# A change to a kernel

A Trainium2 kernel in Tile. Each change is traced through the code before it is run; then its result is given, and at the end why.

## The inputs

From the reference program:

~~~python
D_MODEL = 1024
BATCH = 1
SEQ = 256
DEPTH = 1
HEAD_DIM_A = 64
N_HEADS_A = 8
WIDTH_A = N_HEADS_A * HEAD_DIM_A
DILATED_BRANCHES = ((128, 1), (512, 4), (2048, 16))
N_HEADS_B = 8
QK_NOPE_DIM = 64
QK_ROPE_DIM = 32
V_HEAD_DIM = 64
QK_HEAD_DIM_B = QK_NOPE_DIM + QK_ROPE_DIM
Q_LORA_RANK = 768
KV_LORA_RANK = 256
WIDTH_B = N_HEADS_B * V_HEAD_DIM
ROPE_THETA = 10000.0
MIX_WIDTH = WIDTH_A + WIDTH_B
D_FF = 4 * D_MODEL
REL_BUCKETS = 32
REL_MAX_DIST = 2048
Q_BLOCK = 128
EPS = 1e-6
IN_SPLITS = (WIDTH_A, WIDTH_A, WIDTH_A, Q_LORA_RANK, KV_LORA_RANK, QK_ROPE_DIM)
IN_WIDTH = sum(IN_SPLITS)
kernel_name = "hybrid_dilated_mla_sqrelu_layer"
_drawn_inputs = setup_inputs
def setup_inputs(seed: int = 0) -> dict:
    key = jax.random.key(seed)
    ks = jax.random.split(key, 20)
    f32 = jnp.float32
    def nrm(k, shape, fan_in):
        return jax.random.normal(k, shape, f32) * (fan_in ** -0.5)
    def gain(k, n):
        return 1.0 + 0.05 * jax.random.normal(k, (n,), f32)
    x = jax.random.normal(ks[0], (BATCH, SEQ, D_MODEL), f32)
    offset = jax.random.randint(ks[1], (BATCH, 1), 0, 1024, dtype=jnp.int32)
    positions = jnp.arange(SEQ, dtype=jnp.int32)[None, :] + offset
    return {
        "x": x,
        "positions": positions,
        "norm_mix_g": gain(ks[2], D_MODEL),
        "w_in": nrm(ks[3], (D_MODEL, IN_WIDTH), D_MODEL),
        "qnorm_a_g": gain(ks[4], HEAD_DIM_A),
        "knorm_a_g": gain(ks[5], HEAD_DIM_A),
        "rel_bias": 0.5 * jax.random.normal(ks[6], (REL_BUCKETS, N_HEADS_A), f32),
        "cq_norm_g": gain(ks[7], Q_LORA_RANK),
        "ckv_norm_g": gain(ks[8], KV_LORA_RANK),
        "w_uq": nrm(ks[9], (Q_LORA_RANK, N_HEADS_B * QK_HEAD_DIM_B), Q_LORA_RANK),
        "w_ukv": nrm(ks[10], (KV_LORA_RANK, N_HEADS_B * (QK_NOPE_DIM + V_HEAD_DIM)), KV_LORA_RANK),
        "qnorm_b_g": gain(ks[11], QK_HEAD_DIM_B),
        "knorm_b_g": gain(ks[12], QK_HEAD_DIM_B),
        "w_o": nrm(ks[13], (MIX_WIDTH, D_MODEL), MIX_WIDTH),
        "norm_ffn_g": gain(ks[14], D_MODEL),
        "w_ff1": nrm(ks[15], (D_MODEL, D_FF), D_MODEL),
        "w_ff2": nrm(ks[16], (D_FF, D_MODEL), D_FF),
    }
def setup_inputs(seed=0):
    import zlib
    import numpy as np
    out = dict(_drawn_inputs(seed))
    spreads = {}
    factors = {'norm_mix_g': 3.032,
     'qnorm_a_g': 7.914,
     'knorm_a_g': 6.996,
     'cq_norm_g': 8.0,
     'ckv_norm_g': 5.904,
     'qnorm_b_g': 8.0,
     'knorm_b_g': 8.0,
     'norm_ffn_g': 3.917}
    for name, (base, spread) in spreads.items():
        noise = np.random.default_rng([zlib.crc32(name.encode()), seed]).standard_normal(out[name].shape)
        drawn = base * np.exp(spread * noise) if base else spread * noise
        out[name] = __import__('jax').numpy.asarray(drawn.astype(out[name].dtype))
    for name, factor in factors.items():
        out[name] = (out[name] * factor).astype(out[name].dtype)
    return out
~~~

## The kernel

This version passes the check below.

~~~python
import math
from contextlib import ExitStack
import numpy as np
import concourse.bass as bass
import concourse.tile as tile
from concourse import mybir
from concourse._compat import with_exitstack
from concourse.masks import make_identity
F32 = mybir.dt.float32
F32R = mybir.dt.float32r
I32 = mybir.dt.int32
AF = mybir.ActivationFunctionType
ALU = mybir.AluOpType
AX = mybir.AxisListType
P = 128
S = 256
NT = S // P
DM = 1024
KD = DM // P
H = 8
DA = 64
NOPE, ROPE = 64, 32
DB = NOPE + ROPE
DV = 64
QR, KVR = 768, 256
KQ, KKV = QR // P, KVR // P
DFF = 4096
FB = 512
NFB = DFF // FB
BUCKETS, MAX_DIST = 32, 2048
BRANCHES = ((128, 1), (512, 4), (2048, 16))
EPS = 1e-6
NEG = -1e30
MASK = 1e29
LOWEST = -3.0e38
NDIST = 384
CQ0, KV0 = 3 * 512, 3 * 512 + QR
HR = ROPE // 2
MAGIC = 12582912.0
def shape_constants():
    dist = np.arange(NDIST) - (P - 1)
    safe = np.maximum(dist, 1).astype(np.float32)
    exact = BUCKETS // 2
    large = exact + (np.log(safe / exact) / math.log(MAX_DIST / exact) * (BUCKETS - exact)).astype(np.int64)
    bucket = np.where(dist < exact, dist, np.minimum(large, BUCKETS - 1))
    onehot = np.zeros((BUCKETS, NDIST), np.float32)
    count = np.zeros(NDIST, np.int64)
    for i, d in enumerate(dist):
        if d >= 0:
            onehot[bucket[i], i] = 1.0
            count[i] = sum(d % dil == 0 and d <= window for window, dil in BRANCHES)
    lnc = np.where(count > 0, np.log(np.maximum(count, 1)), NEG).astype(np.float32)
    half = np.arange(0, ROPE, 2, dtype=np.float32) / np.float32(ROPE)
    inv = (np.float32(1.0) / np.power(np.float32(10000.0), half).astype(np.float32)).astype(np.float32)
    return onehot, np.tile(lnc, (BUCKETS, 1)), inv
ONEHOT, LNC, INV_FREQ = shape_constants()
G_MIX, G_FFN, G_C, G_QKA, G_QKB, C_ROPE = 0, 8, 16, 24, 26, 28
C_INV = C_ROPE + 2 * ROPE
NCOLS = C_INV + HR
R_RB, R_OH, R_LC = 0, H, H + NDIST
NROWS = H + 2 * NDIST
CHUNK = 2048
SOURCE = {"cq0": "w_in", "cq1": "w_in", "kv": "w_in", "qa": "w_in", "ka": "w_in", "va": "w_in", "uq0": "w_uq",
          "uq1": "w_uq", "ukv0": "w_ukv", "ukv1": "w_ukv", "wo": "w_o", "ff1": "w_ff1", "ff2": "w_ff2"}
CHUNKS = [(f"{z}a", 4 * i, 4, c, 512) for z, c in (("q", 0), ("k", 512)) for i in range(2)]
CHUNKS += [(f"cq{b}", 4 * i, 4, CQ0 + 384 * b, 384) for b in range(2) for i in range(2)]
CHUNKS += [("kv", 4 * i, 4, KV0, KVR + ROPE) for i in range(2)]
CHUNKS += [("va", 4 * i, 4, 1024, 512) for i in range(2)]
CHUNKS += [(f"uq{b}", 4 * i, 4 - 2 * i, 384 * b, 384) for b in range(2) for i in range(2)]
CHUNKS += [(f"ukv{b}", 0, 2, 512 * b, 512) for b in range(2)]
CHUNKS += [("wo", 0, 4, 512 * b, 512) for b in range(2)]
CHUNKS += [("wo", 4 + 2 * i, 2, 512 * b, 512) for i in range(2) for b in range(2)]
_FF1 = [[("ff1", 4 * i, 4, n * FB, FB) for i in range(2)] for n in range(NFB)]
_FF2 = [[("ff2", 4 * n + 2 * i, 2, 0, DM) for i in range(2)] for n in range(NFB)]
CHUNKS += _FF1[0] + sum([_FF1[n] + _FF2[n - 1] for n in range(1, NFB)], []) + _FF2[NFB - 1]
OFFSETS = [0]
for _c in CHUNKS:
    OFFSETS.append(OFFSETS[-1] + P * _c[2] * _c[4])
PIECE = 1024
PIECES = []
for _i, _c in enumerate(CHUNKS):
    _step = -(-_c[2] // -(-_c[2] * _c[4] // PIECE))
    PIECES += [(_i, _r, min(_step, _c[2] - _r), _c[4]) for _r in range(0, _c[2], _step)]
PIECES[:2] = [(0, i, 1, 512) for i in range(4)]
PARTS = 5
WARM = 4
STEPS = "q0*6 q1*6 k0*2 a0 Q1 k1 Q0 k1 K0 w a1 s0 K1 s1 w s2 w t0 s3 w*2 t1 s4 t2 s5 w t3 v0 t4 w*2 t5 w v1 w*5 h0 w*2 h1"
WO_STEPS = [(k, b) for b in range(2) for k in range(4)]
WO_STEPS += [(4, 0), (5, 0), (4, 1), (6, 0), (7, 0), (5, 1), (6, 1), (7, 1)]
def pieces(value, bits, n):
    out = []
    for _ in range(n):
        e = math.frexp(value)[1] if value else 0
        q = round(value * 2.0 ** (bits - e)) * 2.0 ** (e - bits)
        out.append(q)
        value -= q
    return out + [value]
TWO_PI_HI = pieces(2 * math.pi * 4096, 7, 5)
TWO_PI = pieces(2 * math.pi, 12, 2)
SIN = [(-1.0) ** i / math.factorial(2 * i + 1) for i in range(7)]
class Products:
    def __init__(self, tc):
        self.tc = tc
        self.in_order = False
    def _issue(self, ins):
        return self.tc.keep_in_program_order(ins) if self.in_order else ins
    def matmul(self, **kw):
        return self._issue(self.tc.nc.tensor.matmul(**kw))
    def transpose(self, **kw):
        return self._issue(self.tc.nc.tensor.transpose(**kw))
@with_exitstack
def tile_layer(ctx, tc, x, xt, pos_in, cols_in, rows_in, w_all, out):
    nc = tc.nc
    V, A, G, T = nc.vector, nc.scalar, nc.gpsimd, Products(tc)
    const = ctx.enter_context(tc.tile_pool(name="const", bufs=1))
    keep = ctx.enter_context(tc.tile_pool(name="keep", bufs=1))
    big = ctx.enter_context(tc.tile_pool(name="big", bufs=2))
    two = ctx.enter_context(tc.tile_pool(name="two", bufs=3))
    raws = ctx.enter_context(tc.tile_pool(name="raws", bufs=3))
    his = ctx.enter_context(tc.tile_pool(name="his", bufs=PARTS))
    los = ctx.enter_context(tc.tile_pool(name="los", bufs=PARTS))
    nats = ctx.enter_context(tc.tile_pool(name="nats", bufs=4))
    half = ctx.enter_context(tc.tile_pool(name="half", bufs=5))
    pts = ctx.enter_context(tc.tile_pool(name="pts", bufs=3))
    sqs = ctx.enter_context(tc.tile_pool(name="sqs", bufs=2))
    small = ctx.enter_context(tc.tile_pool(name="small", bufs=1))
    dram = ctx.enter_context(tc.tile_pool(name="dram", bufs=1, space=bass.MemoryType.DRAM))
    acc = ctx.enter_context(tc.tile_pool(name="acc", bufs=4, space=bass.MemoryType.PSUM))
    mm = ctx.enter_context(tc.tile_pool(name="mm", bufs=2, space=bass.MemoryType.PSUM))
    sc = ctx.enter_context(tc.tile_pool(name="sc", bufs=2, space=bass.MemoryType.PSUM))
    def bank(pool=mm):
        return pool.tile([P, 512], F32, name=pool.name)
    def halft(cols=512):
        return half.tile([P, 512], F32, name="half")[:, :cols]
    def tiny(n, name, bufs=1):
        return small.tile([P, n], F32, name=name, bufs=bufs)
    warm = halft(S)
    V.memset(warm, 0.0)
    touch = tiny(2, "touch")
    V.memset(touch, 0.0)
    A.activation(out=touch[:, 0:1], in_=touch[:, 1:2], func=AF.Exp)
    xraw = big.tile([P, KD, S], F32, name="big")
    cols = const.tile([P, NCOLS], F32, name="cols")
    A.dma_start(out=cols, in_=cols_in)
    rows = big.tile([P, KD * S], F32, name="big")[0:BUCKETS, 0:NROWS]
    pos_i = const.tile([P, NT], I32, name="pos_i")
    xs = [keep.tile([P, DM], F32, name=f"x{t}") for t in range(NT)]
    queue = {"load": 0, "split": 0, "at": 0, "raw": {}, "parts": {}}
    def load_next(cuts=(0,)):
        i = queue["load"]
        _, _, a, _, n = CHUNKS[i]
        raw = raws.tile([P, CHUNK], F32, name="raw")[:, :a * n]
        o = OFFSETS[i]
        src = w_all[o:o + P * a * n].rearrange("(p n) -> p n", p=P)
        queue["raw"][i] = raw.rearrange("p (a n) -> p a n", a=a)
        queue["load"] += 1
        for c0, c1 in zip(cuts, cuts[1:] + (a,)):
            nc.sync.dma_start(out=raw[:, c0 * n:c1 * n], in_=src[:, c0 * n:c1 * n])
            yield
    def split_next():
        i = queue["split"]
        c, r, a, n = PIECES[i]
        while queue["load"] <= c:
            list(load_next())
        raw = queue["raw"][c][:, r:r + a, :]
        hi, lo = (p.tile([P, PIECE], F32R, name=p.name)[:, :a * n].rearrange("p (a n) -> p a n", a=a) for p in (his, los))
        A.copy(out=hi, in_=raw)
        V.tensor_tensor(out=lo, in0=raw, in1=hi.bitcast(F32), op=ALU.subtract)
        queue["parts"][i] = hi, lo
        queue["split"] += 1
    def weights(name):
        i = queue["at"]
        assert CHUNKS[PIECES[i][0]][0] == name, (PIECES[i], name)
        if queue["split"] == i:
            split_next()
        queue["at"] += 1
        return queue["parts"].pop(i)
    ident = const.tile([P, P], F32, name="ident")
    make_identity(nc, ident)
    mhalf = const.tile([P, 32], F32, name="mhalf")
    G.memset(mhalf, -0.5)
    w_ps = bank(sc)
    for i in range(WARM):
        T.matmul(out=w_ps[:, 0:S], lhsT=warm[:, 0:P], rhs=warm, start=True, stop=True)
    def rsqrt(out, in_, n):
        G.tensor_tensor(out=out, in0=in_, in1=mhalf[:, :n], op=ALU.pow)
    def gain(i):
        return cols[:, i:i + 1]
    def split_scaled(src, g, hi, lo):
        a = A.activation(out=hi, in_=src, func=AF.Copy, scale=g)
        v = V.scalar_tensor_tensor(out=lo, in0=src, scalar=g, in1=hi.bitcast(F32), op0=ALU.mult, op1=ALU.subtract)
        return a.ins, v.ins
    def transposed_split(srcs, k0, n, g0, hi, lo):
        for j in range(0, n, 2):
            w = min(2, n - j)
            ps = bank()
            for jj in range(w):
                for t in range(NT):
                    T.transpose(out=ps[:, jj * S + t * P:jj * S + (t + 1) * P], in_=srcs[t][:, (j + jj) * P:(j + jj + 1) * P], identity=ident)
            for jj in range(w):
                k = k0 + j + jj
                a = split_scaled(ps[:, jj * S:(jj + 1) * S], gain(g0 + k), hi[:, k, :], lo[:, k, :])
        return a
    def pair():
        z = two.tile([P, KD, 2, S], F32R, name="two")
        return z[:, :, 0, :], z[:, :, 1, :], z
    def three(outs, act, w, k, j, first, last, cs=slice(None)):
        hi, lo = act[:2]
        whi, wlo = (z[:, j, cs] for z in w)
        for t in range(NT):
            ts = slice(t * P, (t + 1) * P)
            o = outs[t][:, :whi.shape[1]]
            T.matmul(out=o, lhsT=hi[:, k, ts], rhs=whi, start=first, stop=False)
            T.matmul(out=o, lhsT=hi[:, k, ts], rhs=wlo, start=False, stop=False)
            T.matmul(out=o, lhsT=lo[:, k, ts], rhs=whi, start=False, stop=last)
    def project_steps(name, act, k0, n, done):
        ps = [bank(acc) for _ in range(NT)]
        j = 0
        while j < n:
            w = weights(name)
            for i in range(w[0].shape[1]):
                three(ps, act, w, k0 + j, i, j == 0, j == n - 1)
                j += 1
                if j == n:
                    done(ps)
                yield
    def project(name, act, k0, n):
        ps = []
        for _ in project_steps(name, act, k0, n, ps.extend):
            pass
        return ps
    xT = pair()
    starts = [load_next((0, 1, 2, 3)), load_next((0, 2)), load_next((0, 2))]
    next(starts[0])
    for k in range(0, KD, 2):
        nc.sync.dma_start(out=xraw[:, k:k + 2, :], in_=xt[k * P:(k + 2) * P, :].rearrange("(k p) s -> p k s", p=P))
        next(starts[k // 4])
        if k == 0:
            split_next()
        elif k == 2:
            next(starts[0])
        for kk in (k, k + 1):
            split_scaled(xraw[:, kk, :], gain(G_MIX + kk), xT[0][:, kk, :], xT[1][:, kk, :])
            if kk == 2:
                split_next()
        split_next()
    next(starts[2])
    nc.sync.dma_start(out=rows, in_=rows_in)
    nc.sync.dma_start(out=xs[0], in_=x[0:P, :])
    next(starts[2])
    nc.sync.dma_start(out=xs[1], in_=x[P:2 * P, :])
    nc.sync.dma_start(out=pos_i, in_=pos_in)
    def sumsq(src, dst):
        junk = sqs.tile([P, DM], mybir.dt.bfloat16, name="sqs")
        return A.activation(out=junk[:, :src.shape[1]], in_=src, func=AF.Square, accum_out=dst)
    ssx = tiny(NT, "ssx")
    for t in range(NT):
        sumsq(xs[t], ssx[:, t:t + 1])
    G.tensor_scalar(out=ssx, in0=ssx, scalar1=1.0 / DM, scalar2=EPS, op0=ALU.mult, op1=ALU.add)
    rstd = tiny(NT, "rstd")
    rsqrt(rstd, ssx, NT)
    eps_x = tiny(NT, "eps_x")
    G.tensor_scalar(out=eps_x, in0=ssx, scalar1=EPS, scalar2=None, op0=ALU.mult)
    b_ps = bank(sc)
    T.matmul(out=b_ps[0:H, 0:NDIST], lhsT=rows[:, R_RB:R_RB + H], rhs=rows[:, R_OH:R_OH + NDIST], start=True, stop=True)
    vec = const.tile([H, NDIST], F32, name="vec")
    V.tensor_tensor(out=vec, in0=b_ps[0:H, 0:NDIST], in1=rows[0:H, R_LC:R_LC + NDIST], op=ALU.add)
    vec_d = dram.tile([H, NDIST], F32, name="vec_d")
    A.dma_start(out=vec_d, in_=vec)
    bias_r = big.tile([P, H, S], F32, name="big")
    A.dma_start(out=bias_r, in_=bass.AP(tensor=vec_d.tensor, offset=vec_d.offset, ap=[[1, P], [NDIST, H], [1, S]]))
    causal = const.tile([P, S], F32, name="causal")
    G.memset(causal, 0.0)
    G.affine_select(out=causal[:, P:], in_=causal[:, P:], pattern=[[-1, P]], compare_op=ALU.is_ge, fill=MASK, base=0, channel_multiplier=1)
    kT_a = big.tile([P, H, S], F32, name="big")
    G.memset(kT_a, 0.0)
    va, vb = ([keep.tile([P, H, DV], F32, name=f"{n}{t}") for t in range(NT)] for n in ("va", "vb"))
    qT_a = keep.tile([P, H // 2, S], F32, name="qT_a")
    qk_a = tiny(1, "qk_a")
    V.scalar_tensor_tensor(out=qk_a, in0=gain(G_QKA), scalar=1.0 / math.sqrt(DA), in1=gain(G_QKA + 1), op0=ALU.mult, op1=ALU.mult)
    def head_sums(src, dst):
        h, d = src.shape[1:]
        sqv = sqs.tile([P, 512], F32, name="sqs")[:, :h * d].rearrange("p (h d) -> p h d", h=h)
        A.activation(out=sqv, in_=src, func=AF.Square)
        V.tensor_reduce(out=dst, in_=sqv, op=ALU.add, axis=AX.X)
    for name in ("qa", "ka"):
        ps = project(name, xT, 0, KD)
        for t in range(NT):
            ts = slice(t * P, (t + 1) * P)
            p3 = ps[t].rearrange("p (h d) -> p h d", h=H)
            s_ = tiny(H, f"s_{name}{t}")
            head_sums(p3, s_)
            G.tensor_scalar(out=s_, in0=s_, scalar1=1.0 / DA, scalar2=eps_x[:, t:t + 1], op0=ALU.mult, op1=ALU.add)
            rsqrt(s_, s_, H)
            nat = halft()
            V.tensor_tensor(out=nat.rearrange("p (h d) -> p h d", h=H), in0=p3, in1=s_.unsqueeze(2).broadcast_to([P, H, DA]), op=ALU.mult)
            tp = bank()
            for i in range(H // 2):
                T.transpose(out=tp[:, i * P:(i + 1) * P], in_=nat[:, i * P:(i + 1) * P], identity=ident)
            t3 = tp.rearrange("p (h s) -> p h s", s=P)
            if name == "qa":
                A.activation(out=qT_a[:, :, ts], in_=t3, func=AF.Copy, scale=qk_a[:, 0:1])
            else:
                kv = kT_a.rearrange("p (h two) s -> p h two s", two=2)
                V.tensor_copy(out=kv[0:64, :, 0, ts], in_=t3[0:64])
                A.copy(out=kv[64:128, :, 1, ts], in_=t3[64:128])
    UNITS = [(h0, t, hs) for h0 in (0, 4) for t, hs in ((0, range(h0, h0 + 4)), (1, range(h0, h0 + 2)), (1, range(h0 + 2, h0 + 4)))]
    def scores(unit, qT, kT):
        _, t, hs = unit
        nk = (t + 1) * P
        ps = bank(sc).rearrange("p (h k) -> p h k", h=len(hs))
        for i, h in enumerate(hs):
            T.matmul(out=ps[:, i, :], lhsT=qT(h)[:, t * P:(t + 1) * P], rhs=kT(h)[:, 0:nk], start=True, stop=True)
        return ps
    def probs(unit, ps, mask, scale):
        _, t, hs = unit
        nk = (t + 1) * P
        n = len(hs)
        sb = halft().rearrange("p (h k) -> p h k", h=n)
        mx = tiny(8, "mx", bufs=6)
        for i, h in enumerate(hs):
            V.tensor_tensor_reduce(out=sb[:, i, :], in0=ps[:, i, :], in1=mask(h)[:, S - nk:], op0=ALU.add, op1=ALU.min,
                                   scale=scale(t, h), scalar=-LOWEST, accum_out=mx[:, i:i + 1])
        for i in range(n):
            A.activation(out=sb[:, i, :], in_=sb[:, i, :], func=AF.Exp, scale=-1.0, bias=mx[:, i:i + 1], accum_out=mx[:, 4 + i:5 + i])
        V.reciprocal(out=mx[:, 4:4 + n], in_=mx[:, 4:4 + n])
        for i in range(n):
            V.tensor_scalar(out=sb[:, i, :], in0=sb[:, i, :], scalar1=mx[:, 4 + i:5 + i], scalar2=None, op0=ALU.mult)
        return sb
    def keys_first(unit, sb, pT):
        h0, t, hs = unit
        flat = sb.rearrange("p h k -> p (h k)")
        ps = bank()
        for i in range(4):
            T.transpose(out=ps[:, i * P:(i + 1) * P], in_=flat[:, i * P:(i + 1) * P], identity=ident)
        i = hs[0] - h0
        if t == 0:
            V.tensor_copy(out=pT[:, :, 0, :], in_=ps.rearrange("p (h s) -> p h s", h=4))
        else:
            A.copy(out=pT[:, i:i + 2, 1:3, :], in_=ps.rearrange("p (h k s) -> p h k s", h=2, k=2))
    def pt_tiles():
        return {h0: pts.tile([P, 4, 3, P], F32, name="pts") for h0 in (0, 4)}
    mT = pair()
    def values(h0, pT, v, k0, pool):
        ps = bank(pool).rearrange("p (g s) -> p g s", g=2)
        for g in range(2):
            for kt in range(NT):
                for i in range(2):
                    T.matmul(out=ps[i * DV:(i + 1) * DV, g, kt * P:], lhsT=v[kt][:, h0 + 2 * g + i, :],
                             rhs=pT[:, 2 * g + i, 2 * kt:2 + kt, :], start=kt == 0, stop=kt == 1, skip_group_check=True)
        k = k0 + h0 // 2
        A.copy(out=mT[0][:, k:k + 2, :], in_=ps)
        V.tensor_tensor(out=mT[1][:, k:k + 2, :], in0=ps, in1=mT[0][:, k:k + 2, :].bitcast(F32), op=ALU.subtract)
    pT_a = pt_tiles()
    for u in UNITS:
        ps = scores(u, lambda h: qT_a[:, h // 2, :], lambda h: kT_a[:, h, :])
        keys_first(u, probs(u, ps, lambda h: bias_r[:, h, ::-1], lambda t, h: -1.0), pT_a[u[0]])
    cn = [nats.tile([P, QR + KVR], F32, name="nats") for t in range(NT)]
    kr = [keep.tile([P, ROPE], F32, name=f"kr{t}") for t in range(NT)]
    cT = pair()
    ssc = tiny(4 * NT, "ssc")
    for b in range(2):
        ps = project(f"cq{b}", xT, 0, KD)
        for t in range(NT):
            V.tensor_copy(out=cn[t][:, b * 384:(b + 1) * 384], in_=ps[t][:, :384])
            sumsq(cn[t][:, b * 384:(b + 1) * 384], ssc[:, b * NT + t:b * NT + t + 1])
        transposed_split([c[:, b * 384:] for c in cn], 3 * b, 3, G_C, *cT[:2])
    ps = project("kv", xT, 0, KD)
    for t in range(NT):
        V.tensor_copy(out=cn[t][:, QR:], in_=ps[t][:, :KVR])
        V.tensor_copy(out=kr[t], in_=ps[t][:, KVR:KVR + ROPE])
        sumsq(cn[t][:, QR:], ssc[:, 2 * NT + t:2 * NT + t + 1])
        sumsq(kr[t], ssc[:, 3 * NT + t:3 * NT + t + 1])
    transposed_split([c[:, QR:] for c in cn], KQ, KKV, G_C, *cT[:2])
    G.tensor_tensor(out=ssc[:, NT:2 * NT], in0=ssc[:, 0:NT], in1=ssc[:, NT:2 * NT], op=ALU.add)
    mc = tiny(2 * NT, "mc")
    for i, n in enumerate((QR, KVR)):
        sl = slice(i * NT, (i + 1) * NT)
        G.tensor_scalar(out=mc[:, sl], in0=ssc[:, (i + 1) * NT:(i + 2) * NT], scalar1=1.0 / n, scalar2=None, op0=ALU.mult)
        G.tensor_tensor(out=mc[:, sl], in0=mc[:, sl], in1=eps_x, op=ALU.add)
    fc = tiny(2 * NT, "fc")
    rsqrt(fc, mc, 2 * NT)
    m_kv, f_kv = mc[:, NT:], fc[:, NT:]
    eps_q, add_k, by_kr = (tiny(NT, n) for n in ("eps_q", "add_k", "by_kr"))
    G.tensor_scalar(out=eps_q, in0=mc[:, 0:NT], scalar1=EPS, scalar2=None, op0=ALU.mult)
    G.tensor_tensor(out=by_kr, in0=rstd, in1=rstd, op=ALU.mult)
    G.tensor_tensor(out=add_k, in0=ssc[:, 3 * NT:], in1=by_kr, op=ALU.mult)
    G.tensor_scalar(out=add_k, in0=add_k, scalar1=1.0 / DB, scalar2=EPS, op0=ALU.mult, op1=ALU.add)
    G.tensor_tensor(out=add_k, in0=add_k, in1=m_kv, op=ALU.mult)
    G.tensor_tensor(out=by_kr, in0=m_kv, in1=f_kv, op=ALU.mult)
    G.tensor_tensor(out=by_kr, in0=by_kr, in1=rstd, op=ALU.mult)
    ang = [const.tile([P, NT, HR], F32, name=f"ang{i}") for i in range(4)]
    pos = const.tile([P, NT], F32, name="pos")
    V.tensor_copy(out=pos, in_=pos_i)
    a0, kh, kl, r = ang
    full = [P, NT, HR]
    inv = cols[:, C_INV:C_INV + HR]
    V.tensor_tensor(out=a0, in0=pos.unsqueeze(2).broadcast_to(full), in1=inv.unsqueeze(1).broadcast_to(full), op=ALU.mult)
    def turns(out, in_, period):
        V.tensor_scalar(out=out, in0=in_, scalar1=1.0 / period, scalar2=MAGIC, op0=ALU.mult, op1=ALU.add)
        V.tensor_scalar(out=out, in0=out, scalar1=MAGIC, scalar2=None, op0=ALU.subtract)
    def less(out, in_, k, part):
        V.scalar_tensor_tensor(out=out, in0=k, scalar=-part, in1=in_, op0=ALU.mult, op1=ALU.add)
    turns(kh, a0, 2 * math.pi * 4096)
    for part in TWO_PI_HI[:3]:
        less(a0, a0, kh, part)
    less(r, a0, kh, TWO_PI_HI[3])
    turns(kl, r, 2 * math.pi)
    for k, part in ((kl, TWO_PI[0]), (kh, TWO_PI_HI[3]), (kl, TWO_PI[1]), (kh, TWO_PI_HI[4]), (kl, TWO_PI[2]), (kh, TWO_PI_HI[5])):
        less(a0, a0, k, part)
    arg = const.tile([P, NT, 2, HR], F32, name="arg")
    V.scalar_tensor_tensor(out=r, in0=a0, scalar=-1.0, in1=a0, op0=ALU.mult, op1=ALU.max)
    V.tensor_scalar(out=arg[:, :, 0, :], in0=r, scalar1=-1.0, scalar2=math.pi / 2, op0=ALU.mult, op1=ALU.add)
    V.tensor_scalar(out=r, in0=a0, scalar1=-1.0, scalar2=math.pi, op0=ALU.mult, op1=ALU.add)
    V.tensor_tensor(out=a0, in0=a0, in1=r, op=ALU.min)
    V.tensor_scalar(out=r, in0=a0, scalar1=-1.0, scalar2=-math.pi, op0=ALU.mult, op1=ALU.add)
    V.tensor_tensor(out=arg[:, :, 1, :], in0=a0, in1=r, op=ALU.max)
    af = arg.rearrange("p t c f -> p (t c f)")
    sq = const.tile([P, NT * ROPE], F32, name="sq")
    trig = const.tile([P, NT, 2, HR], F32, name="trig")
    tf = trig.rearrange("p t c f -> p (t c f)")
    V.tensor_tensor(out=sq, in0=af, in1=af, op=ALU.mult)
    V.tensor_scalar(out=tf, in0=sq, scalar1=SIN[6], scalar2=None, op0=ALU.mult)
    for c in SIN[5:0:-1]:
        V.scalar_tensor_tensor(out=tf, in0=tf, scalar=c, in1=sq, op0=ALU.add, op1=ALU.mult)
    V.scalar_tensor_tensor(out=tf, in0=tf, scalar=1.0, in1=af, op0=ALU.add, op1=ALU.mult)
    tabs = []
    for i in range(2):
        tab_c = const.tile([P, NT, ROPE], F32, name=f"tabc{i}")
        tab_s = const.tile([P, NT, ROPE], F32, name=f"tabs{i}")
        g1, g2 = (cols[:, C_ROPE + i * ROPE + z * HR:C_ROPE + i * ROPE + (z + 1) * HR].unsqueeze(1).broadcast_to(full) for z in range(2))
        cos, sin = trig[:, :, 0, :], trig[:, :, 1, :]
        V.tensor_tensor(out=tab_c[:, :, 0:HR], in0=cos, in1=g1, op=ALU.mult)
        V.tensor_tensor(out=tab_c[:, :, HR:], in0=cos, in1=g2, op=ALU.mult)
        V.scalar_tensor_tensor(out=tab_s[:, :, 0:HR], in0=sin, scalar=-1.0, in1=g2, op0=ALU.mult, op1=ALU.mult)
        V.tensor_tensor(out=tab_s[:, :, HR:], in0=sin, in1=g1, op=ALU.mult)
        tabs.append((tab_c, tab_s))
    def rotate(eng, src, tab, t):
        n = src.shape[1]
        c, s_ = tab[0][:, t, :], tab[1][:, t, :]
        hs = [P, n, HR]
        tmp = tiny(4 * ROPE, "rot", bufs=4)[:, :n * ROPE].rearrange("p (h d) -> p h d", h=n)
        eng.tensor_tensor(out=tmp[:, :, 0:HR], in0=src[:, :, HR:], in1=s_[:, 0:HR].unsqueeze(1).broadcast_to(hs), op=ALU.mult)
        eng.tensor_tensor(out=tmp[:, :, HR:], in0=src[:, :, 0:HR], in1=s_[:, HR:].unsqueeze(1).broadcast_to(hs), op=ALU.mult)
        eng.tensor_tensor(out=src, in0=src, in1=c.unsqueeze(1).broadcast_to([P, n, ROPE]), op=ALU.mult)
        eng.tensor_tensor(out=src, in0=src, in1=tmp, op=ALU.add)
    for t in range(NT):
        rotate(G, kr[t].unsqueeze(1), tabs[1], t)
        G.tensor_scalar(out=kr[t], in0=kr[t], scalar1=by_kr[:, t:t + 1], scalar2=None, op0=ALU.mult)
    ps = project("va", xT, 0, KD)
    for t in range(NT):
        A.activation(out=va[t], in_=ps[t].rearrange("p (h d) -> p h d", h=H), func=AF.Copy, scale=rstd[:, t:t + 1])
    qT_b = big.tile([P, H, S], F32, name="big")
    kT_b = big.tile([P, H, S], F32, name="big")
    qn, kn = ([nats.tile([P, QR + KVR], F32, name="nats")[:, :H * DB].rearrange("p (h d) -> p h d", h=H) for _ in range(NT)] for _ in range(2))
    qk_b = tiny(1, "qk_b")
    V.scalar_tensor_tensor(out=qk_b, in0=gain(G_QKB), scalar=-1.0 / math.sqrt(DB), in1=gain(G_QKB + 1), op0=ALU.mult, op1=ALU.mult)
    s_q = [tiny(NT * 4, f"s_q{b}").rearrange("p (t h) -> p t h", t=NT) for b in range(2)]
    def heads_first(nat, h0, dst, ts, scale):
        tp = bank()
        for i in range(4):
            T.transpose(out=tp[0:DB, i * P:(i + 1) * P], in_=nat[:, h0 + i, :], identity=ident)
        t3 = tp[0:DB].rearrange("p (h s) -> p h s", h=4)
        if scale is not None:
            A.activation(out=dst[0:DB, h0:h0 + 4, ts], in_=t3, func=AF.Copy, scale=scale)
        else:
            V.tensor_copy(out=dst[0:DB, h0:h0 + 4, ts], in_=t3)
    def have_q(b, ps):
        hs = slice(4 * b, 4 * b + 4)
        for t in range(NT):
            p3 = ps[t][:, :4 * DB].rearrange("p (h d) -> p h d", h=4)
            A.copy(out=qn[t][:, hs, :], in_=p3)
            head_sums(p3, s_q[b][:, t, :])
            rotate(V, qn[t][:, hs, NOPE:], tabs[0], t)
            G.tensor_scalar(out=s_q[b][:, t, :], in0=s_q[b][:, t, :], scalar1=1.0 / DB, scalar2=eps_q[:, t:t + 1], op0=ALU.mult, op1=ALU.add)
        both = s_q[b].rearrange("p t h -> p (t h)")
        rsqrt(both, both, NT * 4)
    def have_kv(b, ps):
        hs = slice(4 * b, 4 * b + 4)
        for t in range(NT):
            p3 = ps[t].rearrange("p (h d) -> p h d", h=4)
            s_ = tiny(4, f"s_k{b}{t}")
            A.copy(out=kn[t][:, hs, 0:NOPE], in_=p3[:, :, 0:NOPE])
            head_sums(p3[:, :, 0:NOPE], s_)
            G.tensor_scalar(out=s_, in0=s_, scalar1=1.0 / DB, scalar2=add_k[:, t:t + 1], op0=ALU.mult, op1=ALU.add)
            rsqrt(s_, s_, 4)
            A.activation(out=vb[t][:, hs, :], in_=p3[:, :, NOPE:], func=AF.Copy, scale=f_kv[:, t:t + 1])
            for src, c in ((kn[t][:, hs, 0:NOPE], slice(0, NOPE)), (kr[t].unsqueeze(1).broadcast_to([P, 4, ROPE]), slice(NOPE, DB))):
                d = src.shape[2]
                V.tensor_tensor(out=kn[t][:, hs, c], in0=src, in1=s_.unsqueeze(2).broadcast_to([P, 4, d]), op=ALU.mult)
    def out_proj():
        parts = {}
        for k, b in WO_STEPS:
            if not o_ps:
                o_ps.extend([bank(acc) for _ in range(NT)] for _ in range(2))
            if (k // 2, b) not in parts:
                parts[k // 2, b] = weights("wo")
            three(o_ps[b], mT, parts[k // 2, b], k, k % 2, k == 0, k == KD - 1)
            yield
    o_ps, sb = [], {}
    pT_b = pt_tiles()
    hT = pair()
    def begin(i):
        ps = scores(UNITS[i], lambda h: qT_b[0:DB, h, :], lambda h: kT_b[0:DB, h, :])
        sb[i] = probs(UNITS[i], ps, lambda h: causal, lambda t, h: s_q[h // 4][:, t, h % 4:h % 4 + 1])
    def residual(b):
        cs = slice(b * 512, (b + 1) * 512)
        for t in range(NT):
            V.tensor_tensor(out=xs[t][:, cs], in0=o_ps[b][t], in1=xs[t][:, cs], op=ALU.add)
        return transposed_split([z[:, cs] for z in xs], 4 * b, 4, G_FFN, *hT[:2])
    def turn(nat, b, dst, scale):
        for t in range(NT):
            heads_first(nat[t], 4 * b, dst, slice(t * P, (t + 1) * P), scale)
    runs = {"w": out_proj()}
    for b in range(2):
        runs[f"q{b}"] = project_steps(f"uq{b}", cT, 0, KQ, lambda ps, b=b: have_q(b, ps))
        runs[f"k{b}"] = project_steps(f"ukv{b}", cT, KQ, KKV, lambda ps, b=b: have_kv(b, ps))
    single = {
        "Q": lambda i: turn(qn, i, qT_b, qk_b[0:DB, 0:1]),
        "K": lambda i: turn(kn, i, kT_b, None),
        "a": lambda i: values(4 * i, pT_a[4 * i], va, 0, sc),
        "s": begin,
        "t": lambda i: keys_first(UNITS[i], sb.pop(i), pT_b[UNITS[i][0]]),
        "v": lambda i: values(4 * i, pT_b[4 * i], vb, 4, mm),
    }
    T.in_order = True
    for step in STEPS.split():
        name, _, times = step.partition("*")
        if name in runs:
            for _ in range(int(times or 1)):
                next(runs[name])
        elif name[0] == "h":
            h_done = residual(int(name[1]))
        else:
            single[name[0]](int(name[1]))
    T.in_order = False
    f_ps, hid = [], {}
    def ff1(n):
        ps = [bank(pool) for pool in ((sc, sc, mm, mm) if n == 0 else (acc,) * 4)]
        ws = {}
        def rows(kq, subs):
            if kq not in ws:
                with ExitStack() as after:
                    if n == 0 and kq == 3:
                        for ins in h_done:
                            after.enter_context(tc.issue_after(ins))
                    ws[kq] = weights("ff1")
            whi, wlo = ws[kq]
            for sub in subs:
                fs = slice(sub * P, (sub + 1) * P)
                for j in range(2):
                    k = 2 * kq + j
                    T.matmul(out=ps[sub], lhsT=whi[:, j, fs], rhs=hT[2][:, k].rearrange("p c s -> p (c s)"), start=k == 0, stop=False)
                    T.matmul(out=ps[sub][:, 0:S], lhsT=wlo[:, j, fs], rhs=hT[0][:, k, :], start=False, stop=k == KD - 1)
        if n == 0:
            for subs in ((0, 1), (2, 3)):
                for kq in range(2):
                    rows(kq, subs)
        for kq in range(2 if n == 0 else 0, 4):
            rows(kq, range(4))
        ht = big.tile([P, KD, S], F32R, name="big")
        for b in range(2):
            sl = slice(2 * b, 2 * b + 2)
            z, s2 = halft(), halft()
            for i in range(2):
                zs = z[:, i * S:(i + 1) * S]
                A.copy(out=zs, in_=ps[2 * b + i][:, S:])
                V.tensor_tensor(out=zs, in0=ps[2 * b + i][:, 0:S], in1=zs, op=ALU.add)
            V.scalar_tensor_tensor(out=s2, in0=z, scalar=0.0, in1=z, op0=ALU.max, op1=ALU.mult)
            s3 = s2.rearrange("p (a s) -> p a s", a=2)
            A.copy(out=ht[:, sl, :], in_=s3)
            V.tensor_tensor(out=ht[:, 4 + 2 * b:6 + 2 * b, :], in0=s3, in1=ht[:, sl, :].bitcast(F32), op=ALU.subtract)
        hid[n] = ht[:, 0:4, :], ht[:, 4:8, :]
    def ff2(n):
        if n == 0:
            f_ps.extend([bank(pool) for _ in range(2)] for pool in (sc, mm))
        for kk in range(4):
            w = weights("ff2")
            for b in range(2):
                three([f_ps[t][b] for t in range(NT)], hid[n], w, kk, 0, n + kk == 0, False, slice(b * 512, (b + 1) * 512))
    def ff2_last(n):
        ws = [weights("ff2") for _ in range(4)]
        hi, lo = hid[n]
        for b in range(2):
            for t in range(NT):
                ts, cs = slice(t * P, (t + 1) * P), slice(b * 512, (b + 1) * 512)
                for kk, (whi, wlo) in enumerate(ws):
                    for i, (a, w) in enumerate(((hi, whi), (hi, wlo), (lo, whi))):
                        T.matmul(out=f_ps[t][b], lhsT=a[:, kk, ts], rhs=w[:, 0, cs], start=False, stop=kk == 3 and i == 2)
                cut = 256 if b == t == 1 else 512
                for c0 in range(0, 512, cut):
                    o = xs[t][:, b * 512 + c0:b * 512 + c0 + cut]
                    V.scalar_tensor_tensor(out=o, in0=f_ps[t][b][:, c0:c0 + cut], scalar=r2[:, t:t + 1], in1=o, op0=ALU.mult, op1=ALU.add)
                    nc.sync.dma_start(out=out[ts, b * 512 + c0:b * 512 + c0 + cut], in_=o)
    ssh = tiny(NT, "ssh")
    for n in range(NFB):
        ff1(n)
        if n == 1:
            with tc.issue_after(h_done[0]):
                for t in range(NT):
                    sumsq(xs[t], ssh[:, t:t + 1])
            G.tensor_scalar(out=ssh, in0=ssh, scalar1=1.0 / DM, scalar2=EPS, op0=ALU.mult, op1=ALU.add)
            r2 = tiny(NT, "r2")
            rsqrt(r2, ssh, NT)
            G.tensor_tensor(out=r2, in0=r2, in1=r2, op=ALU.mult)
        if n:
            ff2(n - 1)
    ff2_last(NFB - 1)
def packed_cols(i):
    rows = [i[n].reshape(-1, P) for n in ("norm_mix_g", "norm_ffn_g", "cq_norm_g", "ckv_norm_g")]
    rows += [np.tile(i[n], 2)[None] for n in ("qnorm_a_g", "knorm_a_g")]
    rows += [np.concatenate([i[n][:NOPE], np.ones(P - NOPE, np.float32)])[None] for n in ("qnorm_b_g", "knorm_b_g")]
    wide = np.concatenate([i["qnorm_b_g"][NOPE:], i["knorm_b_g"][NOPE:], INV_FREQ])
    return np.concatenate([np.concatenate(rows).T, np.broadcast_to(wide, (P, wide.size))], axis=1)
def packed_rows(i):
    return np.concatenate([i["rel_bias"], ONEHOT, LNC], axis=1)
def packed_weights(i):
    return np.concatenate([i[w][k0 * P:(k0 + a) * P, c0:c0 + n].reshape(a, P, n).transpose(1, 0, 2).reshape(-1)
                           for w, k0, a, c0, n in ((SOURCE[c[0]], *c[1:]) for c in CHUNKS)])
def kernel(**inputs):
    import concourse.bacc as _bacc
    from concourse.bass_utils import run_bass_kernel_spmd as _run
    i = {n: np.asarray(a) for n, a in inputs.items()}
    x = i["x"][0]
    laid = {"x": x, "xt": x.T, "positions": i["positions"].reshape(NT, P).T, "cols": packed_cols(i),
            "rows": packed_rows(i), "weights": packed_weights(i)}
    nc = _bacc.Bacc("TRN2", target_bir_lowering=False, num_devices=1)
    arrays, args = {}, []
    for name, a in laid.items():
        a = np.ascontiguousarray(a)
        arrays[f"in_{name}_dram"] = a
        args.append(nc.dram_tensor(f"in_{name}_dram", a.shape, mybir.dt.from_np(a.dtype), kind="ExternalInput").ap())
    out = nc.dram_tensor("out_0_dram", (1, S, DM), F32, kind="ExternalOutput").ap()
    with tile.TileContext(nc, schedule_with_timeline_sim=True) as tc:
        tile_layer(tc, *args, out[0])
    r = _run(nc, [arrays], core_ids=[0])
    return r.results[0]["out_0_dram"]
~~~

## The check

Each version is built for the chip and then run in the instruction-level simulator with its race detector on. The run must end, and the outputs must be finite and agree with the reference within bounds. A version can fail by a data race, a semaphore race, a deadlock, NaN or inf, wrong values, a read of memory that it has not written, or a refusal by the build. The simulator fills memory that was never written with NaN and refuses most reads of bytes that still belong to an earlier tile. Tile gives a tile its slot at its first write; tiles of one tag take their slots in the order in which the code first writes them, while other ready work may be reordered; a deadlock over slots is found when the kernel is built.

## Change 1, to the kernel above

~~~diff
--- before.py
+++ after.py
@@ -121,6 +121,7 @@
     los = ctx.enter_context(tc.tile_pool(name="los", bufs=PARTS))
     nats = ctx.enter_context(tc.tile_pool(name="nats", bufs=4))
     half = ctx.enter_context(tc.tile_pool(name="half", bufs=5))
+    stack = ctx.enter_context(tc.tile_pool(name="stack", bufs=1))
     pts = ctx.enter_context(tc.tile_pool(name="pts", bufs=3))
     sqs = ctx.enter_context(tc.tile_pool(name="sqs", bufs=2))
     small = ctx.enter_context(tc.tile_pool(name="small", bufs=1))
@@ -263,7 +264,7 @@
     G.tensor_scalar(out=eps_x, in0=ssx, scalar1=EPS, scalar2=None, op0=ALU.mult)
     b_ps = bank(sc)
     T.matmul(out=b_ps[0:H, 0:NDIST], lhsT=rows[:, R_RB:R_RB + H], rhs=rows[:, R_OH:R_OH + NDIST], start=True, stop=True)
-    vec = const.tile([H, NDIST], F32, name="vec")
+    vec = halft(NDIST)[0:H]
     V.tensor_tensor(out=vec, in0=b_ps[0:H, 0:NDIST], in1=rows[0:H, R_LC:R_LC + NDIST], op=ALU.add)
     vec_d = dram.tile([H, NDIST], F32, name="vec_d")
     A.dma_start(out=vec_d, in_=vec)
@@ -272,10 +273,11 @@
     causal = const.tile([P, S], F32, name="causal")
     G.memset(causal, 0.0)
     G.affine_select(out=causal[:, P:], in_=causal[:, P:], pattern=[[-1, P]], compare_op=ALU.is_ge, fill=MASK, base=0, channel_multiplier=1)
-    kT_a = big.tile([P, H, S], F32, name="big")
-    G.memset(kT_a, 0.0)
+    k_st = big.tile([P, H // 2, 2, S], F32R, name="big")
+    q_hi = stack.tile([P, H // 2, 2, S], F32R, name="stack")
+    q_lo = pts.tile([P, 4, 3, P], F32, name="pts").rearrange("p a b s -> p (a b s)")[:, :H // 2 * S].bitcast(F32R).rearrange("p (h s) -> p h s", s=S)
+    own = (slice(0, DA), slice(DA, P))
     va, vb = ([keep.tile([P, H, DV], F32, name=f"{n}{t}") for t in range(NT)] for n in ("va", "vb"))
-    qT_a = keep.tile([P, H // 2, S], F32, name="qT_a")
     qk_a = tiny(1, "qk_a")
     V.scalar_tensor_tensor(out=qk_a, in0=gain(G_QKA), scalar=1.0 / math.sqrt(DA), in1=gain(G_QKA + 1), op0=ALU.mult, op1=ALU.mult)
     def head_sums(src, dst):
@@ -298,20 +300,27 @@
             for i in range(H // 2):
                 T.transpose(out=tp[:, i * P:(i + 1) * P], in_=nat[:, i * P:(i + 1) * P], identity=ident)
             t3 = tp.rearrange("p (h s) -> p h s", s=P)
-            if name == "qa":
-                A.activation(out=qT_a[:, :, ts], in_=t3, func=AF.Copy, scale=qk_a[:, 0:1])
-            else:
-                kv = kT_a.rearrange("p (h two) s -> p h two s", two=2)
-                V.tensor_copy(out=kv[0:64, :, 0, ts], in_=t3[0:64])
-                A.copy(out=kv[64:128, :, 1, ts], in_=t3[64:128])
+            for i, z in enumerate(own):
+                if name == "qa":
+                    A.activation(out=q_hi[z, :, i, ts], in_=t3[z], func=AF.Copy, scale=qk_a[z, 0:1])
+                    G.tensor_copy(out=q_hi[own[1 - i], :, i, ts], in_=q_hi[z, :, i, ts].bitcast(F32))
+                    V.scalar_tensor_tensor(out=q_lo[z, :, ts], in0=t3[z], scalar=qk_a[z, 0:1], in1=q_hi[z, :, i, ts].bitcast(F32), op0=ALU.mult, op1=ALU.subtract)
+                else:
+                    A.copy(out=k_st[z, :, i, ts], in_=t3[z])
+                    V.tensor_tensor(out=k_st[own[1 - i], :, i, ts], in0=t3[z], in1=k_st[z, :, i, ts].bitcast(F32), op=ALU.subtract)
     UNITS = [(h0, t, hs) for h0 in (0, 4) for t, hs in ((0, range(h0, h0 + 4)), (1, range(h0, h0 + 2)), (1, range(h0 + 2, h0 + 4)))]
-    def scores(unit, qT, kT):
+    def scores(unit, product):
         _, t, hs = unit
         nk = (t + 1) * P
         ps = bank(sc).rearrange("p (h k) -> p h k", h=len(hs))
         for i, h in enumerate(hs):
-            T.matmul(out=ps[:, i, :], lhsT=qT(h)[:, t * P:(t + 1) * P], rhs=kT(h)[:, 0:nk], start=True, stop=True)
+            product(ps[:, i, :], h, slice(t * P, nk), slice(0, nk))
         return ps
+    def product_a(out, h, qs, ks):
+        k = k_st[:, h // 2, h % 2, ks]
+        z = own[h % 2]
+        T.matmul(out=out, lhsT=q_hi[:, h // 2, h % 2, qs], rhs=k, start=True, stop=False)
+        T.matmul(out=out, lhsT=q_lo[z, h // 2, qs], rhs=k[z], start=False, stop=True)
     def probs(unit, ps, mask, scale):
         _, t, hs = unit
         nk = (t + 1) * P
@@ -353,7 +362,7 @@
         V.tensor_tensor(out=mT[1][:, k:k + 2, :], in0=ps, in1=mT[0][:, k:k + 2, :].bitcast(F32), op=ALU.subtract)
     pT_a = pt_tiles()
     for u in UNITS:
-        ps = scores(u, lambda h: qT_a[:, h // 2, :], lambda h: kT_a[:, h, :])
+        ps = scores(u, product_a)
         keys_first(u, probs(u, ps, lambda h: bias_r[:, h, ::-1], lambda t, h: -1.0), pT_a[u[0]])
     cn = [nats.tile([P, QR + KVR], F32, name="nats") for t in range(NT)]
     kr = [keep.tile([P, ROPE], F32, name=f"kr{t}") for t in range(NT)]
@@ -501,7 +510,7 @@
     pT_b = pt_tiles()
     hT = pair()
     def begin(i):
-        ps = scores(UNITS[i], lambda h: qT_b[0:DB, h, :], lambda h: kT_b[0:DB, h, :])
+        ps = scores(UNITS[i], lambda out, h, qs, ks: T.matmul(out=out, lhsT=qT_b[0:DB, h, qs], rhs=kT_b[0:DB, h, ks], start=True, stop=True))
         sb[i] = probs(UNITS[i], ps, lambda h: causal, lambda t, h: s_q[h // 4][:, t, h % 4:h % 4 + 1])
     def residual(b):
         cs = slice(b * 512, (b + 1) * 512)
~~~

### Trace

1. The hunks in order.
- New pool `stack`, bufs=1: one tile `q_hi` [128, 4, 2, 256] f32r, 8 KiB a partition.
- `vec` moves from `const` to a slot of tag `half`, rows 0:8, 384 columns.
- `kT_a` and its memset go. `k_st` (tag `big`, 8 KiB, f32r), `q_hi`, `q_lo` (tag `pts`, first 1024 of 1536 columns, viewed f32r) and `own` arrive. `qT_a` (4 KiB in `keep`) goes.
- The q/k evacuation now writes halves of 64 partitions: ACT copy, GpSimd copy to the other half, DVE residual.
- `scores` takes a `product` callback; `product_a` issues two f32r matmuls per head into the `sc` bank.
- The two callers of `scores` are adapted; the B-side matmul keeps its operands.

2. Space. Added 8192 B (`stack`); removed 4096 (`qT_a`) and 1536 (`vec`); net +2560 B. The new total in bytes per partition:
- `big` 2×8192 = 16384; `two` 3×16384 = 49152; `raws` 3×8192 = 24576; `his` and `los` 2×5×4096 = 40960.
- `nats` 4×4096 = 16384; `half` 5×2048 = 10240; `pts` 3×6144 = 18432; `sqs` 2×2048 = 4096; `stack` 8192.
- `keep`: xs 8192, va/vb 8192, kr 256 = 16640.
- The sum is 205056.
- `const`: cols 448 (108×4 padded), pos_i 32, ident 512, mhalf 128, causal 1024, ang 512, pos 32, arg 256, sq 256, trig 256, tabs 1024 = 4480.
- `small`: rot 4×512 = 2048, mx 6×32 = 192, about 24 tiles of 32 B = 768, so about 3008.
- Total about 212544 B. The Trainium skill, "SBUF — State Buffer", gives about 208 KiB usable. It fits by roughly 300 B, a thin margin that depends on 32-byte padding. The old total was about 209984.

3. `vec` in `half`. Earlier user: `warm`. `V.tensor_tensor(out=vec, ...)` writes rows 0:8, columns 0:384, and `A.dma_start(out=vec_d, in_=vec)` reads exactly that. The slot is released after the DMA, and four `nat` tiles follow in five slots. No starvation.

4. Tag `big`, two slots, in first-write order: `xraw`, `rows`, `bias_r`, `k_st`, `qT_b`, `kT_b`, then the eight `ht` tiles. `k_st` takes the position `kT_a` held, now first written in the "ka" trip. `xraw` is released after the splits and `rows` after `vec`. `bias_r` and `k_st` are both live through the A scores and then released. Two live tiles in two slots.

5. Does removing the memset leave `k_st` bytes unwritten? For each t in 0, 1 and i in 0, 1, ACT writes `k_st[z, :, i, ts]` and DVE writes `k_st[own[1 - i], :, i, ts]`. That covers all 128 partitions, 4 pairs, both i and 256 columns. `q_hi` is covered the same way by ACT and GpSimd. `q_lo[z, :, ts]` is written for both z. Every byte `product_a` reads has a writer. The memset carried no wait that another reader needed.

6. Tag `pts`, three slots: `q_lo`, `pT_a[0]`, `pT_a[4]`, `pT_b[0]`, `pT_b[4]`. Is there a slot cycle? `q_lo` is released after unit 5's scores. `pT_a[0]` and `pT_a[4]` fill the other two slots. `pT_b[0]` is first written at "t0", after "a0" and "a1" have consumed both `pT_a` tiles. Before the change four tiles shared three slots the same way. No deadlock.

7. Values. Columns i*128.. of `nat` hold heads 2i and 2i+1, so after the transpose `t3[0:64]` is the even head and `t3[64:128]` the odd one.
- Head 0 (i=0, z=0:64): `q_hi[:, 0, 0]` = [qhi; qhi] and `k_st[:, 0, 0]` = [khi; klo]. The first matmul over K=128 gives qhi·khi + qhi·klo. The second, `q_lo[0:64]` by `k[0:64]`, adds qlo·khi.
- Head 3 (h//2=1, z=64:128): `k_st[:, 1, 1]` = [klo; khi], with the same three terms.
- Head 7 is the same at pair 3.
- `qk_a` is tiled twice over the partitions, so `qk_a[z]` is the right gain.
- `qs = slice(t * P, nk)` equals the old query slice. Only qlo·klo is dropped, which is small.

8. Operand legality on DVE. In `V.scalar_tensor_tensor(out=q_lo[z], in0=t3[z], scalar=qk_a[z], in1=q_hi[z, ...])` all operands start at z, with one PSUM tensor input. In `V.tensor_tensor(out=k_st[own[1 - i]], in0=t3[z], in1=k_st[z])` the inputs share a start partition and only one lies in SBUF, so the quadrant rule on two SBUF inputs does not apply. The output starts 64 partitions away, at 0 or 64, a quadrant boundary. The GpSimd copy is SBUF to SBUF, also shifted by 64. Whether the builder accepts these shifts, and a GpSimd write as f32r, is decided outside the printed lines; the Trainium skill does not say.

9. PSUM flags. In unit 0 the bank holds four heads of 128 columns. Head 0 issues start=True, then start=False on the same columns; head 1 follows the same pattern. A later start clears bits only, and matmuls complete in program order, so head 0's sum is finished if its pair stays adjacent. Tile keeps the write order on the same PSUM tile.

10. Row tiles. For an even head the second matmul has K=64 at partition 0; for an odd head, K=64 at partition 64. The Trainium skill, "PSUM — Partial Sum Buffer", warns that writes from different row tiles of one tiling mode into one bank and quadrant collide. Can that happen here?
- Order in unit 0's bank: full(h0), rows 0:64 (h0), full(h1), rows 64:128 (h1), full(h2), rows 0:64, full(h3), rows 64:128.
- All write partitions 0:128 of the same bank.
- The half-row matmul of h0 and that of h1 sit in different row tiles, separated only by queue order and one full-array matmul. Two TensorE instructions get no semaphore between them.
- The full matmul occupies all rows, so it cannot overlap either neighbour's rows, and matmuls start and end in program order.
- Physically the full matmul separates them, but no synchronization stands between the row-tile-0 write and the row-tile-64 write to this bank. The first pair is `product_a` for h=0 and h=1 in the first unit. The old code zero-padded `kT_a` and used K=128 throughout, so this exposure is new.

11. Weighing. Coverage, slots and values close. Space fits by a few hundred bytes. Two risks stay open. The partition-shifted GpSimd and DVE writes of step 8 would be met first, at build, but no printed rule refuses them. The same-bank writes from row tiles 0 and 64 in step 10 have only queue order, with a full-row matmul between them on every pair, since start=True of the next head precedes its half matmul on the same tile. That line, `T.matmul(out=out, lhsT=q_hi[:, ...], rhs=k, start=True, stop=False)`, is what closes the riskiest new access. The forecast is a pass, with a bank conflict or a build refusal as the alternatives.

Verdict before the run: it passes the check (chance of passing: 57 in 100).

### Result

The version failed with a data race.

~~~text
PsumBankConflict: PSUM bank conflict (core 0): PE WRITE(sc_414) and the earlier PE WRITE(sc_414) both use PSUM bank 6, partitions 0-31, and nothing orders them: the earlier instruction is PE instruction #156 and engine PE is only synchronized with PE instructions through #149. PSUM collision: two Tensor Engine matmuls from different row tiles (stationary operands at SBUF partitions 0 and 64, tiling mode 64x128) write the same PSUM bank quadrant (partitions 0-127 and 0-127) without ordering. The PE array runs different row tiles of one tiling mode concurrently; on trn2 this is NRT error 1004 (PSUM_COLLISION) at 4 or more fp32 columns per matmul and silently wrong sums at 1-2 columns.
Prior Instruction I-416 :  PE Matmult out=[dt.float32@sc_414_set:[[512, 128], [1, 128]]] in=[dt.float32r@big_212_set:[[2048, 64], [1, 128]], dt.float32r@pts_214_set:[[1536, 64], [1, 128]]] start_tensor_calc=False stop_tensor_calc=True tile_size=(64, 128) tile_position=(0, 0) 
Current Instruction I-418 :  PE Matmult out=[dt.float32@sc_414_set+128:[[512, 128], [1, 128]]] in=[dt.float32r@big_212_set+131328:[[2048, 64], [1, 128]], dt.float32r@pts_214_set+98304:[[1536, 64], [1, 128]]] start_tensor_calc=False stop_tensor_calc=True tile_size=(64, 128) tile_position=(64, 0) 
~~~

## Trying a fix

Step 10 found it: prior I-416 is head 0's `q_lo` matmul, tile_position (0, 0); current I-418 is head 1's, (64, 0). Both have tile_size (64, 128) and write sc_414 in bank 6. A full-row `q_lo` product removes the row tiles.

~~~diff
--- before.py
+++ after.py
@@ -276,5 +276,5 @@
     k_st = big.tile([P, H // 2, 2, S], F32R, name="big")
     q_hi = stack.tile([P, H // 2, 2, S], F32R, name="stack")
-    q_lo = pts.tile([P, 4, 3, P], F32, name="pts").rearrange("p a b s -> p (a b s)")[:, :H // 2 * S].bitcast(F32R).rearrange("p (h s) -> p h s", s=S)
+    q_lo = two.tile([P, H // 2, 2, S], F32R, name="two")
     own = (slice(0, DA), slice(DA, P))
     va, vb = ([keep.tile([P, H, DV], F32, name=f"{n}{t}") for t in range(NT)] for n in ("va", "vb"))
@@ -305,5 +305,6 @@
                     A.activation(out=q_hi[z, :, i, ts], in_=t3[z], func=AF.Copy, scale=qk_a[z, 0:1])
                     G.tensor_copy(out=q_hi[own[1 - i], :, i, ts], in_=q_hi[z, :, i, ts].bitcast(F32))
-                    V.scalar_tensor_tensor(out=q_lo[z, :, ts], in0=t3[z], scalar=qk_a[z, 0:1], in1=q_hi[z, :, i, ts].bitcast(F32), op0=ALU.mult, op1=ALU.subtract)
+                    V.scalar_tensor_tensor(out=q_lo[z, :, i, ts], in0=t3[z], scalar=qk_a[z, 0:1], in1=q_hi[z, :, i, ts].bitcast(F32), op0=ALU.mult, op1=ALU.subtract)
+                    G.tensor_copy(out=q_lo[own[1 - i], :, i, ts], in_=q_lo[z, :, i, ts].bitcast(F32))
                 else:
                     A.copy(out=k_st[z, :, i, ts], in_=t3[z])
@@ -319,7 +320,6 @@
     def product_a(out, h, qs, ks):
         k = k_st[:, h // 2, h % 2, ks]
-        z = own[h % 2]
         T.matmul(out=out, lhsT=q_hi[:, h // 2, h % 2, qs], rhs=k, start=True, stop=False)
-        T.matmul(out=out, lhsT=q_lo[z, h // 2, qs], rhs=k[z], start=False, stop=True)
+        T.matmul(out=out, lhsT=q_lo[:, h // 2, h % 2, qs], rhs=k, start=False, stop=True)
     def probs(unit, ps, mask, scale):
         _, t, hs = unit
~~~

Both products of a head now span 128 partitions, so no two row tiles remain; the duplicate adds only qlo·klo. `q_lo` needs 8192 B in a 16384 B slot of `two`, so no pool grows. First writes run xT, `q_lo`, cT, mT, hT over three slots: mT can follow `q_lo` after unit 5, hT can follow xT after "va". A later fault that this conflict hid is the main risk. Chance of passing: 86 in 100.

The patched version passed the check.

The run confirms that the patched version passes the check; it was not run on a chip. The patch cures the fault, since the K=64 products are gone. It gives up the 4096 B form of `q_lo` for 8192 B in a slot of `two`, adds four GpSimd copies, and makes a later tile of that tag wait for `q_lo`. The forecast's fear of a second, hidden fault did not come true.

## Why change 1 failed

The rule is that of the Trainium skill, "PSUM — Partial Sum Buffer": different row tiles must not write one bank at the same time, and software must synchronise them. Before the change `kT_a` was zero-padded and every A-side score matmul used K=128, so no second row tile arose. An overlap on a chip means error 1004 at these widths.

The trace in hindsight. Step 10 named the exact pair and wrote "no synchronization stands between the row-tile-0 write and the row-tile-64 write to this bank". Step 11 then dismissed it, saying the K=128 matmul "is what closes the riskiest new access".

That rested on step 10's claim that the full matmul "cannot overlap either neighbour's rows". The Trainium skill, "TensorE: Matmul & The Clock Gate", gives program order for starts and ends, but also has one matmul's drain overlapping the next one's fill. A matmul is not a wait, and the check fails two such row-tile writes that nothing but queue order links.

`z = own[h % 2]` together with `range(h0, h0 + 4)` showed both row tiles in one bank, on every schedule, so the forecast should have been a failure of the check by a data race, not a pass. The space sums of step 2 recount correctly. The build risk left open in step 8 did not arise, and the patched version keeps those partition-shifted writes.

To carry over. When a change adds matmuls with K below 128, list the start partition of the stationary operand for every matmul that writes each PSUM bank. Two row tiles of one tiling mode in one bank quadrant need a cure, such as synchronisation, separate banks or, as in the patch, products that span all 128 partitions, and a full-array matmul queued between them does not count as ordering for the check.
